# A change to a kernel

A Trainium2 kernel in Tile for eight cores. Each change is traced through the code before it is run; then its result is given, and at the end why.

## The inputs

From the reference program:

~~~python
D_MODEL = 1024
BATCH = 1
SEQ = 1024
DEPTH = 1
CHUNK = 64
Q_BLOCK = 128
A_HEADS = 8
A_HEAD_DIM = 64
B_Q_HEADS = 16
B_KV_HEADS = 2
B_GROUP = B_Q_HEADS // B_KV_HEADS
B_HEAD_DIM = 64
WINDOW = 128
WINDOW_CHUNKS = WINDOW // CHUNK
NUM_BUCKETS = 32
MAX_DISTANCE = 128
TOTAL_HEADS = A_HEADS + B_Q_HEADS
D_FF = 4 * D_MODEL
DEEPNORM_ALPHA = (2 * DEPTH) ** 0.25
DEEPNORM_BETA = (8 * DEPTH) ** -0.25
LN_EPS = 1e-5
NEG_INF = -1e30
A_QK_WIDTH = A_HEADS * 2 * A_HEAD_DIM
A_V_WIDTH = A_HEADS * 2 * A_HEAD_DIM
B_Q_WIDTH = B_Q_HEADS * B_HEAD_DIM
B_KV_WIDTH = B_KV_HEADS * B_HEAD_DIM
IN_WIDTH = 2 * A_QK_WIDTH + A_V_WIDTH + B_Q_WIDTH + 2 * B_KV_WIDTH + 2 * D_MODEL
kernel_name = 'hybrid_diffattn_swa_sink_gated_deepnorm'
_drawn_inputs = setup_float32
def setup_float32(seed: int = 0) -> dict:
    key = jax.random.key(0)
    ks = jax.random.split(key, 24)
    nrm = jax.random.normal
    f_in = D_MODEL ** -0.5
    col_scale = jnp.concatenate([
        jnp.ones((2 * A_QK_WIDTH,)), jnp.full((A_V_WIDTH,), DEEPNORM_BETA),
        jnp.ones((B_Q_WIDTH + B_KV_WIDTH,)), jnp.full((B_KV_WIDTH,), DEEPNORM_BETA),
        jnp.ones((2 * D_MODEL,))]) * f_in
    return {
        'x': nrm(ks[0], (BATCH, SEQ, D_MODEL)),
        'ln_in_g': 1.0 + 0.02 * nrm(ks[1], (D_MODEL,)),
        'ln_in_b': 0.02 * nrm(ks[2], (D_MODEL,)),
        'rel_bias': 0.5 * nrm(ks[3], (NUM_BUCKETS, TOTAL_HEADS)),
        'w_in': nrm(ks[4], (DEPTH, D_MODEL, IN_WIDTH)) * col_scale,
        'lambda_q1': 0.1 * nrm(ks[5], (DEPTH, A_HEAD_DIM)),
        'lambda_k1': 0.1 * nrm(ks[6], (DEPTH, A_HEAD_DIM)),
        'lambda_q2': 0.1 * nrm(ks[7], (DEPTH, A_HEAD_DIM)),
        'lambda_k2': 0.1 * nrm(ks[8], (DEPTH, A_HEAD_DIM)),
        'subln_g': 1.0 + 0.02 * nrm(ks[9], (DEPTH, 2 * A_HEAD_DIM)),
        'sinks': 0.5 * nrm(ks[10], (DEPTH, B_Q_HEADS)),
        'w_branch_a': nrm(ks[11], (DEPTH, A_V_WIDTH, D_MODEL)) * (DEEPNORM_BETA * A_V_WIDTH ** -0.5),
        'w_branch_b': nrm(ks[12], (DEPTH, B_Q_WIDTH, D_MODEL)) * (DEEPNORM_BETA * B_Q_WIDTH ** -0.5),
        'w_out': nrm(ks[13], (DEPTH, D_MODEL, D_MODEL)) * (DEEPNORM_BETA * f_in),
        'ln1_g': 1.0 + 0.02 * nrm(ks[14], (DEPTH, D_MODEL)),
        'ln1_b': 0.02 * nrm(ks[15], (DEPTH, D_MODEL)),
        'w_ff1': nrm(ks[16], (DEPTH, D_MODEL, D_FF)) * (DEEPNORM_BETA * f_in),
        'w_ff2': nrm(ks[17], (DEPTH, D_FF, D_MODEL)) * (DEEPNORM_BETA * D_FF ** -0.5),
        'ln2_g': 1.0 + 0.02 * nrm(ks[18], (DEPTH, D_MODEL)),
        'ln2_b': 0.02 * nrm(ks[19], (DEPTH, D_MODEL)),
    }
def setup_float32(seed=0):
    import zlib
    import numpy as np
    out = dict(_drawn_inputs(seed))
    spreads = {}
    factors = {'lambda_q1': 200.0,
     'lambda_k1': 5.041,
     'lambda_q2': 7.362,
     'lambda_k2': 8.0,
     'subln_g': 26.971,
     'sinks': 200.0,
     'w_branch_b': 14.882,
     'ln1_g': 7.881,
     'ln1_b': 7.885,
     'ln2_g': 24.738,
     'ln2_b': 24.024}
    for name, (base, spread) in spreads.items():
        noise = np.random.default_rng([zlib.crc32(name.encode()), seed]).standard_normal(out[name].shape)
        drawn = base * np.exp(spread * noise) if base else spread * noise
        out[name] = __import__('jax').numpy.asarray(drawn.astype(out[name].dtype))
    for name, factor in factors.items():
        out[name] = (out[name] * factor).astype(out[name].dtype)
    return out
def setup_inputs():
    return {k: jnp.asarray(v).astype(jnp.bfloat16) for k, v in setup_float32(0).items()}
~~~

## The kernel

This version passes the check below.

~~~python
import math
import numpy as np
import concourse.bass as bass
import concourse.tile as tile
from concourse import mybir
F32 = mybir.dt.float32
BF16 = mybir.dt.bfloat16
ACT = mybir.ActivationFunctionType
ALU = mybir.AluOpType
AX = mybir.AxisListType
ALPHA = 2.0 ** 0.25
EPS = 1e-5
NEG = -1e30
GROUPS = [list(range(8))]
def input_shard_spec():
    return {"x": (None, ("core_a", "core_b", "hbm"), None)}
def _onehots():
    starts = [0, 1, 2, 3, 4, 5, 6, 7, 8, 12, 16, 23, 32, 46, 64, 91]
    oh = np.zeros((32, 768), np.float32)
    for t in range(384):
        d = t - 255
        n = abs(d)
        b = max(i for i in range(16) if starts[i] <= n)
        if d > 0:
            b += 16
        oh[b, t] = 1.0
        oh[b, 384 + t] += 1.0
        oh[15, 384 + t] -= 1.0
    return oh
def kernel(tc, ins, outs):
    nc = tc.nc
    x = ins["x"][0]
    w_in = ins["w_in"][0]
    out = outs[0][0]
    pid = nc.sync.partition_id()
    kvh = pid // 4
    from contextlib import ExitStack
    with ExitStack() as es:
        es.enter_context(nc.allow_non_contiguous_dma(reason="small vectors"))
        const = es.enter_context(tc.tile_pool(name="const", bufs=1))
        sb = es.enter_context(tc.tile_pool(name="sb", bufs=1))
        wp = es.enter_context(tc.tile_pool(name="wp", bufs=12))
        xp = es.enter_context(tc.tile_pool(name="xp", bufs=8))
        st = es.enter_context(tc.tile_pool(name="st", bufs=4))
        wk = es.enter_context(tc.tile_pool(name="wk", bufs=2))
        ps = es.enter_context(tc.tile_pool(name="ps", bufs=2, space=bass.MemoryType.PSUM))
        dr = es.enter_context(tc.tile_pool(name="dr", bufs=1, space=bass.MemoryType.DRAM))
        ident = const.tile([128, 128], BF16, name="ident")
        nc.gpsimd.memset(ident[:], 1.0)
        nc.gpsimd.affine_select(out=ident[:], in_=ident[:], compare_op=ALU.is_equal, fill=0.0, base=0, pattern=[[-1, 128]], channel_multiplier=1)
        jrev = const.tile([128, 128], BF16, name="jrev")
        nc.gpsimd.memset(jrev[:], 1.0)
        nc.gpsimd.affine_select(out=jrev[:], in_=jrev[:], compare_op=ALU.is_equal, fill=0.0, base=-127, pattern=[[1, 128]], channel_multiplier=1)
        sel2 = const.tile([128, 4], BF16, name="sel2")
        nc.gpsimd.tensor_add(sel2[:], ident[:, 0:4], ident[:, 64:68])
        sel = const.tile([128, 4, 128], BF16, name="sel")
        nc.gpsimd.tensor_copy(sel[:], sel2[:].unsqueeze(2).to_broadcast([128, 4, 128]))
        epst = const.tile([128, 2], F32, name="epst")
        nc.gpsimd.memset(epst[:], -0.5)
        paced = []
        def pdma(out, in_, depth):
            d = nc.sync.dma_start(out=out, in_=in_)
            if len(paced) >= depth:
                tc.add_manual_dep(d.ins, paced[-depth].ins.name, mybir.DependencyInfo(mybir.DependencyClass.Sync, mybir.DependencyReason.DATA), reason="pace")
            paced.append(d)
            return d
        xt = xp.tile([128, 1024], BF16, name="xt", tag="xt", bufs=4)
        nc.sync.dma_start(out=xt[:], in_=x[:, :])
        gbrow = const.tile([32, 128], BF16, name="gbrow")
        for j, nm in enumerate(["ln_in_g", "ln_in_b"]):
            nc.sync.dma_start(out=gbrow[j * 8:(j + 1) * 8, :], in_=ins[nm].rearrange("(k p) -> k p", p=128))
        tbl = const.tile([32, 3], BF16, name="tbl")
        nc.sync.dma_start(out=tbl[:, 0:1], in_=ins["rel_bias"][:, bass.ds(pid, 1)])
        nc.sync.dma_start(out=tbl[:, 1:3], in_=ins["rel_bias"][:, bass.ds(pid * 2 + 8, 2)])
        oh_d = nc.inline_tensor(_onehots(), name="oh_const")
        oh = const.tile([32, 768], BF16, name="oh")
        nc.gpsimd.dma_start(out=oh[:], in_=oh_d[:])
        for j, nm in enumerate(["ln1_g", "ln1_b"]):
            nc.gpsimd.dma_start(out=gbrow[16 + j * 8:24 + j * 8, :], in_=ins[nm][0].rearrange("(k p) -> k p", p=128))
        wq = sb.tile([128, 8, 960], BF16, name="wq", tag="wqu")
        w_in_k = w_in.rearrange("(k p) n -> p k n", p=128)
        QA, KA, QB, KB, VA, VB, GA, GB = 0, 128, 256, 384, 512, 640, 704, 832
        def load_wq(off, src, n=128):
            pdma(wq[:, :, off:off + n], w_in_k[:, :, bass.ds(src, n)], 2)
        load_wq(QA, pid * 128)
        load_wq(KA, pid * 128 + 1024)
        load_wq(VA, pid * 128 + 2048)
        load_wq(VB, kvh * 64 + 4224, 64)
        load_wq(QB, pid * 128 + 3072)
        load_wq(KB, kvh * 64 + 4096, 64)
        load_wq(KB + 64, kvh * 64 + 4096, 64)
        load_wq(GA, pid * 128 + 4352)
        load_wq(GB, pid * 128 + 5376)
        sink = const.tile([128, 2], BF16, name="sink")
        nc.sync.dma_start(out=sink[:], in_=ins["sinks"][0:1, bass.ds(pid * 2, 2)].to_broadcast([128, 2]))
        lamv = const.tile([128, 4, 64], BF16, name="lamv")
        subg = const.tile([128, 1], BF16, name="subg")
        for j, nm in enumerate(["lambda_q1", "lambda_k1", "lambda_q2", "lambda_k2"]):
            nc.sync.dma_start(out=lamv[:, j, :], in_=ins[nm][0:1, :].to_broadcast([128, 64]))
        nc.sync.dma_start(out=subg[:], in_=ins["subln_g"][0:1, :].rearrange("o p -> p o"))
        bc = {}
        def load_bc(nm):
            bc[nm] = const.tile([128, 1024], BF16, name="bc_" + nm)
            pdma(bc[nm][:], ins[nm][0:1, :].to_broadcast([128, 1024]), 2)
        def wtile():
            return wp.tile([128, 4096], BF16, name="w")
        def load_rows(nm, j):
            w = wtile()
            pdma(w[:].rearrange("p (k n) -> p k n", k=4), ins[nm][0][j * 512:(j + 1) * 512, :].rearrange("(k p) n -> p k n", p=128), 2)
            return w
        wba = [load_rows("w_branch_a", j) for j in range(2)]
        wbb = [load_rows("w_branch_b", j) for j in range(2)]
        wout = [load_rows("w_out", j) for j in range(2)]
        load_bc("ln2_g"); load_bc("ln2_b")
        wf1 = []
        w_ff1_k = ins["w_ff1"][0].rearrange("(k p) n -> p k n", p=128)
        for j in range(8):
            w = wtile()
            pdma(w[:].rearrange("p (k n) -> p k n", k=8), w_ff1_k[:, :, j * 512:(j + 1) * 512], 2)
            wf1.append(w)
        wf2 = [load_rows("w_ff2", j) for j in range(8)]
        vecp = ps.tile([3, 384], F32, name="vecp", tag="mm")
        nc.tensor.matmul(vecp[:], tbl[:], oh[:, 0:384], start=True, stop=True)
        vecp2 = ps.tile([1, 384], F32, name="vecp2", tag="mm")
        nc.tensor.matmul(vecp2[:], tbl[:, 0:1], oh[:, 384:768], start=True, stop=True)
        vec = const.tile([3, 384], BF16, name="vec")
        vecA = const.tile([1, 384], BF16, name="vecA")
        nc.scalar.copy(vec[:], vecp[:])
        nc.scalar.copy(vecA[:], vecp2[:])
        vd = dr.tile([4, 384], BF16, name="vd")
        nc.scalar.dma_start(out=vd[0:3, :], in_=vec[:])
        nc.scalar.dma_start(out=vd[3:4, :], in_=vecA[:])
        bias = const.tile([128, 3, 256], BF16, name="bias")
        for j, row in enumerate([3, 1, 2]):
            base = vd[row:row + 1, 0:1]
            ap = bass.AP(tensor=base.tensor, offset=base.offset, ap=[[1, 128], [1, 256]])
            nc.scalar.dma_start(out=bias[:, j, :], in_=ap)
        nc.gpsimd.memset(bias[64:128, 0, 192:256], NEG)
        for j in (1, 2):
            nc.gpsimd.memset(bias[64:128, j, 0:64], NEG)
            nc.gpsimd.memset(bias[64:128, j, 192:256], NEG)
            nc.gpsimd.memset(bias[0:64, j, 0:128], NEG)
        gb = const.tile([128, 32], F32, name="gb")
        gbp = ps.tile([128, 32], BF16, name="gbp", tag="tp")
        nc.tensor.transpose(gbp[:], gbrow[:], ident[:32, :32])
        nc.vector.tensor_copy(gb[:], gbp[:])
        def late_smalls():
            lp = const.tile([128, 2, 64], F32, name="lp")
            lv = lamv[:].rearrange("p (a b) d -> p a b d", b=2)
            nc.gpsimd.tensor_mul(lp[:], lv[:, :, 0, :], lv[:, :, 1, :])
            ls = const.tile([128, 2], F32, name="ls")
            nc.vector.reduce_sum(ls[:], lp[:], axis=AX.X)
            le = const.tile([128, 2], F32, name="le")
            nc.scalar.activation(le[:], ls[:], ACT.Exp)
            nlam = const.tile([128, 1], F32, name="nlam")
            nc.vector.tensor_sub(nlam[:], le[:, 1:2], le[:, 0:1])
            nc.vector.tensor_scalar_add(nlam[:], nlam[:], -0.2)
            sg = const.tile([128, 1], F32, name="sg")
            nc.vector.tensor_scalar_mul(sg[:], subg[:], 0.8)
            sink4 = const.tile([128, 2, 4], F32, name="sink4")
            nsink4 = const.tile([128, 2, 4], F32, name="nsink4")
            for b in range(4):
                nc.gpsimd.tensor_copy(sink4[:, :, b], sink[:])
            nc.gpsimd.tensor_scalar_mul(nsink4[:], sink4[:], -1.0)
            return nlam, sg, sink4, nsink4
        def ln_stats(halves, eps=EPS):
            s = st.tile([128, 2, 6], F32, name="bst")
            for h in range(2):
                nc.vector.bn_stats(s[:, h, :], halves[h])
            mv = st.tile([128, 2], F32, name="mv")
            nc.vector.bn_aggr(mv[:], s[:].rearrange("p a b -> p (a b)"))
            rs = st.tile([128, 1], F32, name="rs")
            nc.vector.tensor_scalar_add(rs[:], mv[:, 1:2], eps)
            nc.gpsimd.tensor_tensor(rs[:], rs[:], epst[:, 0:1], ALU.pow)
            return mv, rs
        def ln_T(halves, goff, eps, dst):
            mv, rs = ln_stats(halves, eps)
            nmr = st.tile([128, 1], F32, name="nmr")
            nc.vector.scalar_tensor_tensor(nmr[:], mv[:, 0:1], -1.0, rs[:], ALU.mult, ALU.mult)
            ns = [wk.tile([128, 512], BF16, name="lnn%d" % h, bufs=1) for h in range(2)]
            nc.vector.tensor_scalar(ns[0][:], halves[0], mv[:, 0:1], rs[:], ALU.subtract, ALU.mult)
            nc.scalar.activation(ns[1][:], halves[1], ACT.Identity, scale=rs[:], bias=nmr[:])
            for h in range(2):
                tp = ps.tile([128, 4, 128], BF16, name="tpr", tag="tp")
                for k in range(4):
                    nc.tensor.transpose(tp[:, k, :], ns[h][:, k * 128:(k + 1) * 128], ident[:])
                for k in range(4):
                    kk = h * 4 + k
                    if h == 0:
                        nc.vector.tensor_scalar(dst[:, kk, :], tp[:, k, :], gb[:, goff + kk:goff + kk + 1], gb[:, goff + 8 + kk:goff + 9 + kk], ALU.mult, ALU.add)
                    else:
                        nc.scalar.activation(dst[:, kk, :], tp[:, k, :], ACT.Identity, bias=gb[:, goff + 8 + kk:goff + 9 + kk], scale=gb[:, goff + kk:goff + kk + 1])
        hTh = [sb.tile([128, 8, 4, 128], BF16, name="hT%d" % q, tag="big%d" % q) for q in range(2)]
        def h_rhs(k, half):
            return hTh[k // 4][:, half * 4:half * 4 + 4, k % 4, :]
        def h_lhs(k, t):
            return hTh[k // 4][:, t, k % 4, :]
        qaT = sb.tile([128, 1024], BF16, name="qaT", tag="s_qaT")
        kaT = sb.tile([128, 1024], BF16, name="kaT", tag="s_kaT")
        qbT = sb.tile([128, 1024], BF16, name="qbT", tag="s_qbT")
        kbT = sb.tile([128, 1024], BF16, name="kbT", tag="s_kbT")
        va = sb.tile([128, 8, 129], BF16, name="va", tag="s_va")
        nc.gpsimd.memset(va[:, :, 128:129], 1.0)
        vb = sb.tile([128, 8, 65], BF16, name="vb", tag="s_vb")
        nc.gpsimd.memset(vb[:, :, 64:65], 1.0)
        def proj_A():
            pp = [(ps.tile([128, 2, 512], F32, name="pA", tag="S"), qaT, QA, 0.125), (ps.tile([128, 2, 512], F32, name="pA", tag="S"), kaT, KA, None)]
            for q in range(2):
                for p, dst, off, sc in pp:
                    for half in range(2):
                        for k in range(q * 4, q * 4 + 4):
                            nc.tensor.matmul(p[:, half, :], wq[:, k, off:off + 128], h_rhs(k, half), start=(k == 0), stop=(k == 7))
            for p, dst, off, sc in pp:
                for half in range(2):
                    cs = slice(half * 512, half * 512 + 512)
                    if sc:
                        nc.scalar.mul(dst[:, cs], p[:, half, :], sc)
                    else:
                        nc.vector.tensor_copy(dst[:, cs], p[:, half, :])
        def proj_T(half, items):
            cs = slice(half * 512, half * 512 + 512)
            for dst, off, sc in items:
                p = ps.tile([128, 512], F32, name="mm", tag="mm")
                for k in range(8):
                    nc.tensor.matmul(p[:], wq[:, k, off:off + 128], h_rhs(k, half), start=(k == 0), stop=(k == 7))
                if sc:
                    nc.scalar.mul(dst[:, cs], p[:], sc)
                else:
                    nc.vector.tensor_copy(dst[:, cs], p[:])
        def proj_V(half):
            for t in range(4):
                tt = half * 4 + t
                p = ps.tile([128, 512], F32, name="mm", tag="mm")
                for k in range(8):
                    nc.tensor.matmul(p[:, 0:192], h_lhs(k, tt), wq[:, k, VA:VA + 192], start=(k == 0), stop=(k == 7))
                nc.scalar.copy(va[:, tt, 0:128], p[:, 0:128])
                nc.scalar.copy(vb[:, tt, 0:64], p[:, 128:192])
        def gates(half):
            for g, off in ((0, GA), (1, GB)):
                p = ps.tile([128, 512], F32, name="mm", tag="mm")
                for k in range(8):
                    nc.tensor.matmul(p[:], wq[:, k, off:off + 128], h_rhs(k, half), start=(k == 0), stop=(k == 7))
                nc.scalar.activation(e2s[:, half * 4:half * 4 + 4, g, :], p[:].rearrange("p (s t) -> p s t", s=4), ACT.Tanh, scale=0.5)
        e1s = sb.tile([128, 8, 2, 128], BF16, name="e1s")
        e2s = sb.tile([128, 8, 2, 128], BF16, name="e2s")
        nms, mTs = {}, {}
        for key in ("A0", "A1", "B0", "B1"):
            nms[key] = sb.tile([128, 2, 64], BF16, name="nm" + key)
            nc.gpsimd.memset(nms[key][:], 0.0)
        def units_a(i):
            return [(b0, min(4, i + 1 - b0)) for b0 in range(0, i + 1, 4)]
        def max_T(key):
            tp = ps.tile([128, 128], BF16, name="mtp", tag="tp")
            nc.tensor.transpose(tp[:], nms[key][:].rearrange("p a b -> p (a b)"), ident[:])
            mT_ = sb.tile([128, 128], BF16, name="mT" + key)
            nc.vector.tensor_copy(mT_[:], tp[:])
            mTs[key] = mT_
        def max_a(half):
            key = "A%d" % half
            raw = st.tile([128, 2, 4, 2], F32, name="rawA", bufs=1)
            for ii in range(4):
                i = half * 4 + ii
                for u, (j0, nj) in enumerate(units_a(i)):
                    S = ps.tile([128, 2, 512], F32, name="S", tag="S")
                    b0, nb = j0 * 128, nj * 128
                    c0 = max(b0, (i - 1) * 128)
                    hasb = c0 < b0 + nb
                    for m in range(2):
                        nc.tensor.matmul(S[:, m, 0:nb], qaT[m * 64:m * 64 + 64, i * 128:(i + 1) * 128], kaT[m * 64:m * 64 + 64, b0:b0 + nb], start=True, stop=not hasb)
                    if hasb:
                        o = c0 - (i - 1) * 128
                        w = b0 + nb - c0
                        for m in range(2):
                            nc.tensor.matmul(S[:, m, c0 - b0:nb], jrev[:], bias[:, 0, o:o + w], start=False, stop=True)
                    if half == 0:
                        nc.vector.tensor_reduce(nms[key][:, :, ii:ii + 1], S[:, :, 0:nb], axis=AX.X, op=ALU.max, negate=True)
                    else:
                        nc.vector.tensor_reduce(raw[:, :, ii, u:u + 1], S[:, :, 0:nb], axis=AX.X, op=ALU.max, negate=True)
            if half == 1:
                nc.vector.tensor_tensor(nms[key][:, :, 0:4], raw[:, :, :, 0], raw[:, :, :, 1], ALU.min)
            max_T(key)
        def soft_a(i, ss, od):
            half, ii = i // 4, i % 4
            mT_ = mTs["A%d" % half]
            o = ps.tile([128, 2, 129], F32, name="oA", tag="tp")
            pts = []
            for j0, nj in units_a(i):
                S = ps.tile([128, 2, 4, 128], F32, name="ST", tag="S")
                for m in range(2):
                    r = slice(m * 64, m * 64 + 64)
                    nc.tensor.matmul(S[:, m, 0:nj, :], sel[r, ii, :], mT_[r, :].unsqueeze(1).to_broadcast([64, nj, 128]), start=True, stop=False)
                for jj in range(nj):
                    j = j0 + jj
                    near = j >= i - 1
                    for m in range(2):
                        r = slice(m * 64, m * 64 + 64)
                        nc.tensor.matmul(S[:, m, jj, :], kaT[r, j * 128:(j + 1) * 128], qaT[r, i * 128:(i + 1) * 128], start=False, stop=(jj == nj - 1 and not near))
                for jj in range(nj):
                    j = j0 + jj
                    if j >= i - 1:
                        kk = j - (i - 1)
                        for m in range(2):
                            nc.tensor.matmul(S[:, m, jj, :], bias[:, 0, kk * 128:(kk + 1) * 128], jrev[:], start=False, stop=(jj == nj - 1))
                pt = wk.tile([128, 2, 4, 128], BF16, name="P", tag="P", bufs=6)
                nc.scalar.activation(pt[:, :, 0:nj, :], S[:, :, 0:nj, :], ACT.Exp)
                pts.append((j0, nj, pt))
            for m in range(2):
                for j0, nj, pt in pts:
                    for jj in range(nj):
                        j = j0 + jj
                        nc.tensor.matmul(o[:, m, :], pt[:, m, jj, :], va[:, j, :], start=(j == 0), stop=(j == i))
            r2 = st.tile([128, 2], F32, name="r2")
            nc.vector.reciprocal(r2[:], o[:, :, 128])
            c1 = st.tile([128, 1], F32, name="c1")
            nc.vector.tensor_mul(c1[:], r2[:, 1:2], nlam[:])
            t_ = wk.tile([128, 128], F32, name="tt_")
            nc.scalar.activation(t_[:], o[:, 1, 0:128], ACT.Copy, scale=c1[:])
            nc.vector.scalar_tensor_tensor(od[:, ii, :], o[:, 0, 0:128], r2[:, 0:1], t_[:], ALU.mult, ALU.add)
            sq = wk.tile([128, 128], F32, name="sq")
            nc.scalar.activation(sq[:], od[:, ii, :], ACT.Square, accum_out=ss[:, ii:ii + 1])
        def post_a(lo, hi, ss, od):
            half = lo // 4
            n = hi - lo
            a0 = lo % 4
            rr = st.tile([128, 4], F32, name="rr")
            nc.gpsimd.tensor_scalar(rr[:, 0:n], ss[:, a0:a0 + n], 1.0 / 128, EPS, ALU.mult, ALU.add)
            nc.gpsimd.tensor_tensor(rr[:, 0:n], rr[:, 0:n], epst[:, 0:1].to_broadcast([128, n]), ALU.pow)
            y = wk.tile([128, 4, 128], BF16, name="y")
            yp = ps.tile([128, 4, 128], BF16, name="yp", tag="tp")
            for a in range(n):
                nc.vector.tensor_scalar_mul(y[:, a, :], od[:, a0 + a, :], rr[:, a:a + 1])
                nc.tensor.transpose(yp[:, a, :], y[:, a, :], ident[:])
            nc.vector.tensor_scalar_mul(e1s[:, lo:hi, 0, :], yp[:, 0:n, :], sg[:])
        esB = {}
        def max_b(half):
            key = "B%d" % half
            raw = st.tile([128, 2, 4], F32, name="rawB", bufs=2)
            for pp in range(2):
                pr = half * 2 + pp
                S = ps.tile([128, 2, 2, 256], F32, name="Sb", tag="S")
                for b in range(2):
                    i = pr * 2 + b
                    o = 128 if i == 0 else 0
                    k0 = (i - 1) * 128 + o
                    for h in range(2):
                        nc.tensor.matmul(S[:, h, b, o:256], jrev[:], bias[:, 1 + h, o:256], start=True, stop=False)
                    for h in range(2):
                        nc.tensor.matmul(S[:, h, b, o:256], qbT[h * 64:h * 64 + 64, i * 128:(i + 1) * 128], kbT[h * 64:h * 64 + 64, k0:(i + 1) * 128], start=False, stop=True)
                if pr == 0:
                    nc.vector.tensor_reduce(raw[:, :, 0:1], S[:, :, 0:1, 128:256], axis=AX.X, op=ALU.max, negate=True)
                    nc.vector.tensor_reduce(raw[:, :, 1:2], S[:, :, 1:2, :], axis=AX.X, op=ALU.max, negate=True)
                else:
                    nc.vector.tensor_reduce(raw[:, :, pp * 2:pp * 2 + 2], S[:], axis=AX.X, op=ALU.max, negate=True)
            nc.vector.tensor_tensor(nms[key][:, :, 0:4], raw[:], nsink4[:], ALU.min)
            es_ = st.tile([128, 2, 4], F32, name="esb%d" % half, bufs=1)
            nc.gpsimd.tensor_add(es_[:], nms[key][:, :, 0:4], sink4[:])
            nc.scalar.activation(es_[:], es_[:], ACT.Exp)
            esB[half] = es_
            max_T(key)
        def soft_b(pr):
            half, p0 = pr // 2, (pr % 2) * 2
            mT_ = mTs["B%d" % half]
            S = ps.tile([128, 2, 2, 2, 128], F32, name="STb", tag="S")
            lo = [1 if pr * 2 + b == 0 else 0 for b in range(2)]
            for b in range(2):
                for h in range(2):
                    r = slice(h * 64, h * 64 + 64)
                    nc.tensor.matmul(S[:, h, b, lo[b]:2, :], sel[r, p0 + b, :], mT_[r, :].unsqueeze(1).to_broadcast([64, 2 - lo[b], 128]), start=(b == 0), stop=False)
            for b in range(2):
                i = pr * 2 + b
                for kk in range(lo[b], 2):
                    j = i - 1 + kk
                    for h in range(2):
                        r = slice(h * 64, h * 64 + 64)
                        nc.tensor.matmul(S[:, h, b, kk, :], kbT[r, j * 128:(j + 1) * 128], qbT[r, i * 128:(i + 1) * 128], start=False, stop=False)
            for h in range(2):
                for kk in range(2):
                    for b in range(2):
                        if kk >= lo[b]:
                            nc.tensor.matmul(S[:, h, b, kk, :], bias[:, 1 + h, kk * 128:(kk + 1) * 128], jrev[:], start=False, stop=(kk == 1 and b == 1))
            pt = wk.tile([128, 2, 2, 2, 128], BF16, name="Pb", tag="P", bufs=6)
            if pr == 0:
                nc.scalar.activation(pt[:, :, 0, 1, :], S[:, :, 0, 1, :], ACT.Exp)
                nc.scalar.activation(pt[:, :, 1, :, :], S[:, :, 1, :, :], ACT.Exp)
            else:
                nc.scalar.activation(pt[:], S[:], ACT.Exp)
            o = ps.tile([128, 2, 2, 65], F32, name="ob", tag="tp")
            for h in range(2):
                for b in range(2):
                    for kk in range(lo[b], 2):
                        nc.tensor.matmul(o[:, b, h, :], pt[:, h, b, kk, :], vb[:, pr * 2 + b - 1 + kk, :], start=(kk == lo[b]), stop=(kk == 1))
            den = st.tile([128, 2, 2], F32, name="den")
            nc.vector.tensor_tensor(den[:], o[:, :, :, 64], esB[half][:, :, p0:p0 + 2].rearrange("p h b -> p b h"), ALU.add)
            nc.vector.reciprocal(den[:], den[:])
            yb = wk.tile([128, 2, 2, 64], BF16, name="yb")
            yp = ps.tile([128, 2, 128], BF16, name="ybp", tag="tp")
            nc.vector.tensor_tensor(yb[:], o[:, :, :, 0:64], den[:].unsqueeze(3).to_broadcast([128, 2, 2, 64]), ALU.mult)
            for b in range(2):
                nc.tensor.transpose(yp[:, b, :], yb[:, b, :, :].rearrange("p h d -> p (h d)"), ident[:])
            nc.scalar.copy(e1s[:, pr * 2:pr * 2 + 2, 1, :], yp[:])
        B_IT = [(qbT, QB, 0.125), (kbT, KB, None)]
        hOwn = sb.tile([128, 8, 128], BF16, name="hOwn")
        hTs = sb.tile([128, 8, 128], BF16, name="hTs")
        ln_T([xt[:, 0:512], xt[:, 512:1024]], 0, EPS, hOwn)
        with tc.collective(replica_groups=GROUPS, shared_outs=[t[:] for t in hTh], sems=2) as cc:
            for q in range(2):
                cc.remote_dma_broadcast_einops(hTh[q][:].rearrange("p r k t -> p r (k t)"), hOwn[:, q * 4:q * 4 + 4, :].rearrange("p k t -> p (k t)"), remote_sem=cc.sems[q], repeat="R p c -> S p R c")
            for q in range(2):
                cc.wait_inc(cc.sems[q], 16, acquire=[hTh[q][:]])
        nc.gpsimd.tensor_scalar_mul(hTs[:], hOwn[:], 2.0 * ALPHA)
        nlam, sg, sink4, nsink4 = late_smalls()
        proj_A()
        max_a(0)
        proj_V(0)
        max_a(1)
        proj_V(1)
        ods = [wk.tile([128, 4, 128], F32, name="od") for _ in range(2)]
        sss = [st.tile([128, 4], F32, name="ssA") for _ in range(2)]
        for i in range(4):
            soft_a(i, sss[0], ods[0])
        proj_T(0, B_IT)
        proj_T(1, B_IT)
        post_a(0, 4, sss[0], ods[0])
        max_b(0)
        max_b(1)
        for i in range(4, 8):
            soft_a(i, sss[1], ods[1])
        for pr in range(2):
            soft_b(pr)
        post_a(4, 8, sss[1], ods[1])
        for pr in range(2, 4):
            soft_b(pr)
        e1r = xp.tile([128, 8, 2, 128], BF16, name="e1r", tag="xt", bufs=4)
        e2r = xp.tile([128, 8, 2, 128], BF16, name="e2r", tag="xt", bufs=4)
        def a2a(dst, src):
            with tc.collective(replica_groups=GROUPS, shared_outs=[dst[:]], sems=1) as cc:
                (recv,) = cc.sems
                cc.remote_dma_broadcast_einops(dst[:].rearrange("p r a t -> p r (a t)"), src[:].rearrange("p s a t -> p (s a t)"), remote_sem=recv, rearrange="R p (S t) -> S p R t")
                cc.wait_inc(recv, 16, acquire=[dst[:]])
        a2a(e1r, e1s)
        gates(0)
        gates(1)
        a2a(e2r, e2s)
        mTh = [sb.tile([128, 4, 128], BF16, name="mTh%d" % h, tag=("s_qaT", "s_kaT")[h]) for h in range(2)]
        accs = {}
        for br, wts in ((0, wba), (1, wbb)):
            for h in range(2):
                acc = ps.tile([128, 4, 128], F32, name="acc%d%d" % (br, h), tag=("mm", "tp")[br])
                for d in range(4):
                    for k in range(8):
                        c0 = (k % 4) * 1024 + (h * 4 + d) * 128
                        nc.tensor.matmul(acc[:, d, :], wts[k // 4][:, c0:c0 + 128], e1r[:, k, br, :], start=(k == 0), stop=(k == 7))
                accs[br, h] = acc
        tA = xp.tile([128, 8, 128], F32, name="tA", tag="xt", bufs=4)
        for h in range(2):
            nc.vector.scalar_tensor_tensor(tA[:, h * 4:h * 4 + 4, :], e2r[:, h * 4:h * 4 + 4, 0, :], 1.0, accs[0, h][:], ALU.add, ALU.mult)
        for h in range(2):
            tB = wk.tile([128, 4, 128], F32, name="tB", tag="P", bufs=6)
            nc.vector.scalar_tensor_tensor(tB[:], e2r[:, h * 4:h * 4 + 4, 1, :], 1.0, accs[1, h][:], ALU.add, ALU.mult)
            nc.vector.tensor_add(mTh[h][:], tB[:], tA[:, h * 4:h * 4 + 4, :])
        accO = [ps.tile([128, 512], F32, name="accO%d" % n, tag="S") for n in range(2)]
        for q in range(2):
            for n in range(2):
                for k in range(q * 4, q * 4 + 4):
                    nc.tensor.matmul(accO[n][:], mTh[q][:, k % 4, :], wout[q][:, (k % 4) * 1024 + n * 512:(k % 4) * 1024 + n * 512 + 512], start=(k == 0), stop=(k == 7))
                if q == 0:
                    for k in range(4):
                        nc.tensor.matmul(accO[n][:, k * 128:(k + 1) * 128], hTs[:, n * 4 + k, :], ident[:], start=False, stop=False)
        h1T = sb.tile([128, 8, 128], BF16, name="h1T", tag="s_kbT")
        ln_T([a[:] for a in accO], 16, 4.0 * EPS, h1T)
        h1s = sb.tile([128, 8, 128], BF16, name="h1s", tag="s_qbT")
        nc.gpsimd.tensor_scalar_mul(h1s[:], h1T[:], ALPHA)
        uT = sb.tile([128, 32, 128], BF16, name="uT", tag="wqu")
        for j in range(8):
            p = ps.tile([128, 512], F32, name="mm", tag="mm")
            for f in range(4):
                for k in range(8):
                    nc.tensor.matmul(p[:, f * 128:(f + 1) * 128], wf1[j][:, k * 512 + f * 128:k * 512 + (f + 1) * 128], h1T[:, k, :], start=(k == 0), stop=(k == 7))
            rl = wk.tile([128, 512], BF16, name="rl", tag="P", bufs=6)
            nc.scalar.activation(rl[:], p[:], ACT.Relu)
            nc.vector.scalar_tensor_tensor(uT[:, j * 4:(j + 1) * 4, :].rearrange("p a b -> p (a b)"), p[:], 0.0, rl[:], ALU.max, ALU.mult)
        acc2 = [ps.tile([128, 512], F32, name="acc2%d" % n, tag="S") for n in range(2)]
        def ff2(f, n):
            nc.tensor.matmul(acc2[n][:], uT[:, f, :], wf2[f // 4][:, (f % 4) * 1024 + n * 512:(f % 4) * 1024 + n * 512 + 512], start=(f == 0), stop=(f == 31))
        for f in range(28):
            for n in range(2):
                ff2(f, n)
                if f == 0:
                    for k in range(4):
                        nc.tensor.matmul(acc2[n][:, k * 128:(k + 1) * 128], h1s[:, n * 4 + k, :], ident[:], start=False, stop=False)
        for n in range(2):
            for f in range(28, 32):
                ff2(f, n)
        mv, rs = ln_stats([a[:] for a in acc2])
        o1 = xp.tile([128, 1024], F32, name="o1", tag="xt", bufs=4)
        obs, evs = [], []
        for n in range(2):
            sl = slice(n * 512, (n + 1) * 512)
            nc.vector.scalar_tensor_tensor(o1[:, sl], acc2[n][:], mv[:, 0:1], bc["ln2_g"][:, sl], ALU.subtract, ALU.mult)
        for n in range(2):
            sl = slice(n * 512, (n + 1) * 512)
            ob = sb.tile([128, 512], BF16, name="ob%d" % n, tag=("s_vb", "s_qaT")[n])
            nc.vector.scalar_tensor_tensor(ob[:], o1[:, sl], rs[:], bc["ln2_b"][:, sl], ALU.mult, ALU.add)
            obs.append(ob)
            evs.append(sb.tile([128, 8, 512], BF16, name="ev%d" % n, tag="big%d" % n))
        with tc.collective(replica_groups=GROUPS, shared_outs=[e[:] for e in evs], sems=2) as cc:
            for n in range(2):
                cc.remote_dma_broadcast_einops(evs[n][:], obs[n][:], remote_sem=cc.sems[n], repeat="R p c -> S p R c")
            for n in range(2):
                cc.wait_inc(cc.sems[n], 16, acquire=[evs[n][:]])
        ov = out.rearrange("(r p) f -> p r f", p=128)
        for n in range(2):
            nc.sync.dma_start(out=ov[:, :, n * 512:(n + 1) * 512], in_=evs[n][:])
~~~

## The check

Each version is built for the chip and then run in the instruction-level simulator with its race detector on. The run must end, and the outputs must be finite and agree with the reference within bounds. A version can fail by a data race, a semaphore race, a deadlock, NaN or inf, wrong values, a read of memory that it has not written, or a refusal by the build. The simulator fills memory that was never written with NaN and refuses most reads of bytes that still belong to an earlier tile. Tile gives a tile its slot at its first write; tiles of one tag take their slots in the order in which the code first writes them, while other ready work may be reordered; a deadlock over slots is found when the kernel is built.

## Change 1, to the kernel above

~~~diff
--- before.py
+++ after.py
@@ -24,8 +24,7 @@
         if d > 0:
             b += 16
         oh[b, t] = 1.0
-        oh[b, 384 + t] += 1.0
-        oh[15, 384 + t] -= 1.0
+        oh[15, 384 + t] = -1.0
     return oh
 def kernel(tc, ins, outs):
     nc = tc.nc
@@ -66,17 +65,18 @@
             return d
         xt = xp.tile([128, 1024], BF16, name="xt", tag="xt", bufs=4)
         nc.sync.dma_start(out=xt[:], in_=x[:, :])
-        gbrow = const.tile([32, 128], BF16, name="gbrow")
+        gbrow = [const.tile([16, 128], BF16, name="gbrow%d" % q) for q in range(2)]
         for j, nm in enumerate(["ln_in_g", "ln_in_b"]):
-            nc.sync.dma_start(out=gbrow[j * 8:(j + 1) * 8, :], in_=ins[nm].rearrange("(k p) -> k p", p=128))
+            nc.sync.dma_start(out=gbrow[0][j * 8:(j + 1) * 8, :], in_=ins[nm].rearrange("(k p) -> k p", p=128))
         tbl = const.tile([32, 3], BF16, name="tbl")
         nc.sync.dma_start(out=tbl[:, 0:1], in_=ins["rel_bias"][:, bass.ds(pid, 1)])
         nc.sync.dma_start(out=tbl[:, 1:3], in_=ins["rel_bias"][:, bass.ds(pid * 2 + 8, 2)])
+        tblA = const.tile([32, 3], BF16, name="tblA")
+        nc.gpsimd.memset(tblA[:], 0.0)
+        nc.gpsimd.tensor_copy(tblA[:, 0:1], tbl[:, 0:1])
         oh_d = nc.inline_tensor(_onehots(), name="oh_const")
         oh = const.tile([32, 768], BF16, name="oh")
         nc.gpsimd.dma_start(out=oh[:], in_=oh_d[:])
-        for j, nm in enumerate(["ln1_g", "ln1_b"]):
-            nc.gpsimd.dma_start(out=gbrow[16 + j * 8:24 + j * 8, :], in_=ins[nm][0].rearrange("(k p) -> k p", p=128))
         wq = sb.tile([128, 8, 960], BF16, name="wq", tag="wqu")
         w_in_k = w_in.rearrange("(k p) n -> p k n", p=128)
         QA, KA, QB, KB, VA, VB, GA, GB = 0, 128, 256, 384, 512, 640, 704, 832
@@ -84,6 +84,21 @@
             pdma(wq[:, :, off:off + n], w_in_k[:, :, bass.ds(src, n)], 2)
         load_wq(QA, pid * 128)
         load_wq(KA, pid * 128 + 1024)
+        bias = const.tile([128, 3, 256], BF16, name="bias")
+        def load_bias():
+            base = vd[0:1, 0:1]
+            pdma(bias[:], bass.AP(tensor=base.tensor, offset=base.offset, ap=[[1, 128], [384, 3], [1, 256]]), 2)
+        dr_w = []
+        vecp = ps.tile([3, 384], F32, name="vecp", tag="mm")
+        nc.tensor.matmul(vecp[:], tbl[:], oh[:, 0:384], start=True, stop=False)
+        nc.tensor.matmul(vecp[:], tblA[:], oh[:, 384:768], start=False, stop=True)
+        vec = const.tile([3, 384], BF16, name="vec")
+        nc.scalar.copy(vec[:], vecp[:])
+        vd = dr.tile([3, 384], BF16, name="vd")
+        nc.gpsimd.dma_start(out=vd[:], in_=vec[:])
+        for j, nm in enumerate(["ln1_g", "ln1_b"]):
+            nc.sync.dma_start(out=gbrow[1][j * 8:(j + 1) * 8, :], in_=ins[nm][0].rearrange("(k p) -> k p", p=128))
+        load_bias()
         load_wq(VA, pid * 128 + 2048)
         load_wq(VB, kvh * 64 + 4224, 64)
         load_wq(QB, pid * 128 + 3072)
@@ -119,31 +134,18 @@
             pdma(w[:].rearrange("p (k n) -> p k n", k=8), w_ff1_k[:, :, j * 512:(j + 1) * 512], 2)
             wf1.append(w)
         wf2 = [load_rows("w_ff2", j) for j in range(8)]
-        vecp = ps.tile([3, 384], F32, name="vecp", tag="mm")
-        nc.tensor.matmul(vecp[:], tbl[:], oh[:, 0:384], start=True, stop=True)
-        vecp2 = ps.tile([1, 384], F32, name="vecp2", tag="mm")
-        nc.tensor.matmul(vecp2[:], tbl[:, 0:1], oh[:, 384:768], start=True, stop=True)
-        vec = const.tile([3, 384], BF16, name="vec")
-        vecA = const.tile([1, 384], BF16, name="vecA")
-        nc.scalar.copy(vec[:], vecp[:])
-        nc.scalar.copy(vecA[:], vecp2[:])
-        vd = dr.tile([4, 384], BF16, name="vd")
-        nc.scalar.dma_start(out=vd[0:3, :], in_=vec[:])
-        nc.scalar.dma_start(out=vd[3:4, :], in_=vecA[:])
-        bias = const.tile([128, 3, 256], BF16, name="bias")
-        for j, row in enumerate([3, 1, 2]):
-            base = vd[row:row + 1, 0:1]
-            ap = bass.AP(tensor=base.tensor, offset=base.offset, ap=[[1, 128], [1, 256]])
-            nc.scalar.dma_start(out=bias[:, j, :], in_=ap)
         nc.gpsimd.memset(bias[64:128, 0, 192:256], NEG)
         for j in (1, 2):
             nc.gpsimd.memset(bias[64:128, j, 0:64], NEG)
             nc.gpsimd.memset(bias[64:128, j, 192:256], NEG)
             nc.gpsimd.memset(bias[0:64, j, 0:128], NEG)
-        gb = const.tile([128, 32], F32, name="gb")
-        gbp = ps.tile([128, 32], BF16, name="gbp", tag="tp")
-        nc.tensor.transpose(gbp[:], gbrow[:], ident[:32, :32])
-        nc.vector.tensor_copy(gb[:], gbp[:])
+        gbs = []
+        for q in range(2):
+            g_ = const.tile([128, 16], F32, name="gb%d" % q)
+            gbp = ps.tile([128, 16], BF16, name="gbp", tag="tp")
+            nc.tensor.transpose(gbp[:], gbrow[q][:], ident[:16, :16])
+            nc.vector.tensor_copy(g_[:], gbp[:])
+            gbs.append(g_)
         def late_smalls():
             lp = const.tile([128, 2, 64], F32, name="lp")
             lv = lamv[:].rearrange("p (a b) d -> p a b d", b=2)
@@ -170,10 +172,9 @@
             mv = st.tile([128, 2], F32, name="mv")
             nc.vector.bn_aggr(mv[:], s[:].rearrange("p a b -> p (a b)"))
             rs = st.tile([128, 1], F32, name="rs")
-            nc.vector.tensor_scalar_add(rs[:], mv[:, 1:2], eps)
-            nc.gpsimd.tensor_tensor(rs[:], rs[:], epst[:, 0:1], ALU.pow)
+            nc.gpsimd.tensor_scalar(rs[:], mv[:, 1:2], eps, -0.5, ALU.add, ALU.pow)
             return mv, rs
-        def ln_T(halves, goff, eps, dst):
+        def ln_T(halves, gb, eps, dst):
             mv, rs = ln_stats(halves, eps)
             nmr = st.tile([128, 1], F32, name="nmr")
             nc.vector.scalar_tensor_tensor(nmr[:], mv[:, 0:1], -1.0, rs[:], ALU.mult, ALU.mult)
@@ -187,9 +188,9 @@
                 for k in range(4):
                     kk = h * 4 + k
                     if h == 0:
-                        nc.vector.tensor_scalar(dst[:, kk, :], tp[:, k, :], gb[:, goff + kk:goff + kk + 1], gb[:, goff + 8 + kk:goff + 9 + kk], ALU.mult, ALU.add)
+                        nc.vector.tensor_scalar(dst[:, kk, :], tp[:, k, :], gb[:, kk:kk + 1], gb[:, 8 + kk:9 + kk], ALU.mult, ALU.add)
                     else:
-                        nc.scalar.activation(dst[:, kk, :], tp[:, k, :], ACT.Identity, bias=gb[:, goff + 8 + kk:goff + 9 + kk], scale=gb[:, goff + kk:goff + kk + 1])
+                        nc.scalar.activation(dst[:, kk, :], tp[:, k, :], ACT.Identity, bias=gb[:, 8 + kk:9 + kk], scale=gb[:, kk:kk + 1])
         hTh = [sb.tile([128, 8, 4, 128], BF16, name="hT%d" % q, tag="big%d" % q) for q in range(2)]
         def h_rhs(k, half):
             return hTh[k // 4][:, half * 4:half * 4 + 4, k % 4, :]
@@ -324,7 +325,7 @@
             a0 = lo % 4
             rr = st.tile([128, 4], F32, name="rr")
             nc.gpsimd.tensor_scalar(rr[:, 0:n], ss[:, a0:a0 + n], 1.0 / 128, EPS, ALU.mult, ALU.add)
-            nc.gpsimd.tensor_tensor(rr[:, 0:n], rr[:, 0:n], epst[:, 0:1].to_broadcast([128, n]), ALU.pow)
+            nc.gpsimd.tensor_scalar(rr[:, 0:n], rr[:, 0:n], -0.5, None, ALU.pow)
             y = wk.tile([128, 4, 128], BF16, name="y")
             yp = ps.tile([128, 4, 128], BF16, name="yp", tag="tp")
             for a in range(n):
@@ -401,7 +402,7 @@
         B_IT = [(qbT, QB, 0.125), (kbT, KB, None)]
         hOwn = sb.tile([128, 8, 128], BF16, name="hOwn")
         hTs = sb.tile([128, 8, 128], BF16, name="hTs")
-        ln_T([xt[:, 0:512], xt[:, 512:1024]], 0, EPS, hOwn)
+        ln_T([xt[:, 0:512], xt[:, 512:1024]], gbs[0], EPS, hOwn)
         with tc.collective(replica_groups=GROUPS, shared_outs=[t[:] for t in hTh], sems=2) as cc:
             for q in range(2):
                 cc.remote_dma_broadcast_einops(hTh[q][:].rearrange("p r k t -> p r (k t)"), hOwn[:, q * 4:q * 4 + 4, :].rearrange("p k t -> p (k t)"), remote_sem=cc.sems[q], repeat="R p c -> S p R c")
@@ -452,12 +453,15 @@
                         nc.tensor.matmul(acc[:, d, :], wts[k // 4][:, c0:c0 + 128], e1r[:, k, br, :], start=(k == 0), stop=(k == 7))
                 accs[br, h] = acc
         tA = xp.tile([128, 8, 128], F32, name="tA", tag="xt", bufs=4)
+        brm = tc.manual_schedule(engines={mybir.EngineType.DVE})
+        brm.__enter__()
         for h in range(2):
             nc.vector.scalar_tensor_tensor(tA[:, h * 4:h * 4 + 4, :], e2r[:, h * 4:h * 4 + 4, 0, :], 1.0, accs[0, h][:], ALU.add, ALU.mult)
         for h in range(2):
             tB = wk.tile([128, 4, 128], F32, name="tB", tag="P", bufs=6)
             nc.vector.scalar_tensor_tensor(tB[:], e2r[:, h * 4:h * 4 + 4, 1, :], 1.0, accs[1, h][:], ALU.add, ALU.mult)
             nc.vector.tensor_add(mTh[h][:], tB[:], tA[:, h * 4:h * 4 + 4, :])
+        brm.__exit__(None, None, None)
         accO = [ps.tile([128, 512], F32, name="accO%d" % n, tag="S") for n in range(2)]
         for q in range(2):
             for n in range(2):
@@ -467,7 +471,7 @@
                     for k in range(4):
                         nc.tensor.matmul(accO[n][:, k * 128:(k + 1) * 128], hTs[:, n * 4 + k, :], ident[:], start=False, stop=False)
         h1T = sb.tile([128, 8, 128], BF16, name="h1T", tag="s_kbT")
-        ln_T([a[:] for a in accO], 16, 4.0 * EPS, h1T)
+        ln_T([a[:] for a in accO], gbs[1], 4.0 * EPS, h1T)
         h1s = sb.tile([128, 8, 128], BF16, name="h1s", tag="s_qbT")
         nc.gpsimd.tensor_scalar_mul(h1s[:], h1T[:], ALPHA)
         uT = sb.tile([128, 32, 128], BF16, name="uT", tag="wqu")
~~~

### Trace

1. Hunks in order.
 - `_onehots`: columns 384–767 keep only row 15, now −1.
 - `gbrow` becomes two [16,128] tiles. `tblA` [32,3] is new on GpSimd. The ln1 loads leave the GpSimd queue.
 - `bias`, `vecp`, `vec`, `vd`, the ln1 loads (now on sync) and a paced `load_bias` move between `load_wq(KA…)` and `load_wq(VA…)`. `vecp` is now an accumulating pair in tag "mm", and `vd` is [3,384].
 - The old block with `vecp2`, `vecA` and three bias DMAs goes. `gb` becomes `gbs`, with two transposes in tag "tp".
 - `ln_stats` and `post_a` use GpSimd `tensor_scalar` with pow. `ln_T` takes a `gb` tile in place of `goff`.
 - A DVE `manual_schedule` surrounds the branch combine.

2. Bias values. Before, row 3 of `vd` was tbl[b,0] − tbl[15,0], through +1 at b and −1 at 15. Now the first matmul gives `vecp[0,t]` = tbl[b,0]. The second adds `tblA[15,0]`·(−1), and `tblA[:, 0:1]` is copied from `tbl[:, 0:1]`. At t=255, d=0 and b=0, giving tbl[0]−tbl[15]. At t=0, d=−255 and b=15, giving 0, as before. At t=383, d=128 and b=31, giving tbl[31]−tbl[15]. Rows 1 and 2 meet `tblA` columns 1:3, zeroed by `nc.gpsimd.memset(tblA[:], 0.0)`, so nothing is added. Both sums are fp32 in PSUM and round to bf16 once, at `nc.scalar.copy(vec[:], vecp[:])`. The values agree.

3. Accumulation flags. The first `vecp` matmul has start=True and the second start=False, over the same 3 partitions and 384 columns. The Trainium skill's PSUM page says the first clears the bank's bits in the written quadrant and sets them for its columns, and the second adds where they are set. No other group opens in that bank: two live tiles of "mm" hold separate slots. 384 fp32 is 1536 bytes, inside one bank. lhsT [32,3] and rhs [32,384] both start at partition 0.

4. `load_bias` addressing. The source is offset p + 384·j + c. First element 0; middle, p=64, j=1, c=128, is 576; last is 127+768+255 = 1150, below 3·384 = 1152. Destination [128,3,256] matches [128],[3],[256]. The old loop put rows 3, 1, 2 in j=0, 1, 2; now row 0 holds the A vector and rows 1, 2 the B heads, so j maps directly. The source is DRAM, so the rule that partitions come only from dim 0 binds only the destination, whose dim 0 is the partition. Overlapping source reads are allowed.

5. Is the DRAM read ordered after the write? `vd` is written by `nc.gpsimd.dma_start(out=vd[:], in_=vec[:])` and read on the sync queue. Different queues give no order of their own, so a semaphore is needed. The hand-built AP carries `base.tensor` of the tile, and its range falls within the bytes written earlier in code order, so the access history yields the read-after-write. The closure looks up `vd` when called; `load_bias()` stands after the assignment, so there is no unbound name. `dr_w` is an unused list.

6. Could the paced chain lock? With depth 2, `load_bias` waits for QA, VA for KA, VB for `load_bias`. `load_bias` also needs `vd` ← `vec` ← `vecp` ← `tbl`, `tblA`, `oh`. The `tbl` loads are traced on sync before the weights; `oh` is a GpSimd DMA; `tblA` needs `tbl` only. None depends on a later paced DMA. All edges point backwards in code order, and "mm" has a free slot for its first tile. No cycle.

7. Bias masks. The `memset(bias[64:128, …], NEG)` lines remain after `load_bias()` in code, so each waits on the DMA that fills the tile. Their partition starts are 0 and 64, as before. `max_a` and `soft_a` read later.

8. `gbs`. Rows 0–7 are g and 8–15 b in each `gbrow[q]`. The transpose [16,128] → [128,16] uses `ident[:16, :16]`; 16 bf16 elements are an even contiguous run, so the pairing rule for 2-byte transposes is met. `ln_T` reads `gb[:, kk:kk + 1]` and `gb[:, 8 + kk:9 + kk]` for kk 0…7; last index 15. The calls pass `gbs[0]` for the input norm and `gbs[1]` for ln1, which received `ln1_g` and `ln1_b`.
 Do names in a one-buffer pool collide? `ns` is also a comprehension with distinct names, no tag and `bufs=1`, so likely the name makes the tag.
 The "tp" order is gbp, gbp, tpr, tpr. The second gbp needs only the unpaced ln1 loads and is freed by a vector copy, so the two tpr tiles obtain slots.

9. pow. `nc.gpsimd.tensor_scalar(rs[:], mv[:, 1:2], eps, -0.5, ALU.add, ALU.pow)` gives (var+eps)^−0.5, what add followed by pow with `epst` gave. `mv`, `rs`, `rr` are SBUF, so GpSimd touches no PSUM. pow on GpSimd was already used by the tensor form, and two-immediate `tensor_scalar` there already by `rr`. Whether the tensor_scalar form admits pow the Trainium skill does not say. The in-place `rr` statement reads and writes the same [128,n] elements on the same partitions, each core its own, after a tracked predecessor. `epst` is written and no longer read, which is harmless.

10. `manual_schedule`. The DVE order inside is tA0, tA1, tB0, add0, tB1, add1. Inputs: `e2r` from the second exchange; `accs[0,*]` in "mm", `accs[1,*]` in "tp". All four accumulators are complete without any of these DVE results, each tag having two slots. `tB` uses "P" with six slots, whose earlier readers are attention matmuls already traced. `mTh` takes the slots of `qaT` and `kaT`, last read by `soft_a`. `tA` is the fourth tile of "xt", with four buffers. So the code order can always proceed. The body of `manual_schedule` is not printed; nothing shown implies that it drops dependencies.

11. Space. `vecA` (768 B) goes; one extra `gbrow` row set (256 B) and a 6 B `tblA` arrive. The const pool does not grow.

12. Weighing. No step leaves a fault. The riskiest new access is the sync-queue read of `vd`, closed by the tile-based AP lying inside the bytes that `nc.gpsimd.dma_start(out=vd[:], …)` wrote. The remaining doubt is the builder's view of pow in `tensor_scalar` and of `manual_schedule`. The forecast is that the version should pass.

Verdict before the run: it passes the check (chance of passing: 87 in 100).

### Result

The version was refused by the build.

~~~text
AssertionError: tensor_scalar on nc.gpsimd: op0=add and op1=pow must each be one of bypass, add, subtract, mult, max, min, is_equal, is_gt, is_ge, is_le, is_lt, the Pool engine's TENSOR_SCALAR op set (neuron-cc: NCC_IXCG966 "Instruction engine check failed (Pool)"; a bit-vector op pair is a Vector-engine-only form there, NCC_IBIR766). not_equal and the bit-vector ops run on nc.vector.tensor_scalar; divide, pow, mod and abs_max on neither engine's tensor_scalar
~~~

## Trying a fix

The build refuses a `tensor_scalar` on `nc.gpsimd` with op0=add and op1=pow: pow is outside the op set that the message lists for the Pool engine's form. The pair belongs to `nc.gpsimd.tensor_scalar(rs[:], mv[:, 1:2], eps, -0.5, ALU.add, ALU.pow)` in `ln_stats`, first reached through `ln_T` on `xt`. The change wrote it in place of an add on Vector and a GpSimd `tensor_tensor` with pow. The message also rules out pow in Vector's `tensor_scalar`, so moving the line there is no cure. `post_a` holds the same slip, with pow as its first op. The repair has to supply pow through the `tensor_tensor` form, which passed before, with `epst` as the exponent: it is still allocated and set to -0.5. The rest of the change stays.

~~~diff
--- before.py
+++ after.py
@@ -173,5 +173,6 @@
             nc.vector.bn_aggr(mv[:], s[:].rearrange("p a b -> p (a b)"))
             rs = st.tile([128, 1], F32, name="rs")
-            nc.gpsimd.tensor_scalar(rs[:], mv[:, 1:2], eps, -0.5, ALU.add, ALU.pow)
+            nc.vector.tensor_scalar_add(rs[:], mv[:, 1:2], eps)
+            nc.gpsimd.tensor_tensor(rs[:], rs[:], epst[:, 0:1], ALU.pow)
             return mv, rs
         def ln_T(halves, gb, eps, dst):
@@ -326,5 +327,5 @@
             rr = st.tile([128, 4], F32, name="rr")
             nc.gpsimd.tensor_scalar(rr[:, 0:n], ss[:, a0:a0 + n], 1.0 / 128, EPS, ALU.mult, ALU.add)
-            nc.gpsimd.tensor_scalar(rr[:, 0:n], rr[:, 0:n], -0.5, None, ALU.pow)
+            nc.gpsimd.tensor_tensor(rr[:, 0:n], rr[:, 0:n], epst[:, 0:1].to_broadcast([128, n]), ALU.pow)
             y = wk.tile([128, 4, 128], BF16, name="y")
             yp = ps.tile([128, 4, 128], BF16, name="yp", tag="tp")
~~~

Both pow lines return to forms that the passing kernel already built and ran, and no other `tensor_scalar` uses pow. `epst` is written before either reader, and no tile is added, so space does not change. What remains is that the refusal may have hidden a later fault: the `load_bias` read of `vd`, or `manual_schedule` around the branch combine. Their values, ranges and order hold on recounting, so a pass is likely. Chance of passing: 86 in 100.

The patched version passed the check.

The pass confirms that pow in the `tensor_scalar` form was the fault and that nothing behind it fails the check. The patch cures the fault for the check; it was not run on a chip. It gives up the change's shorter pow forms and puts the add in `ln_stats` back on Vector; the rest of the change stays. No run tested the `post_a` hunk alone, so its need rests on the message's rule.

## Why change 1 failed

The deciding rule comes from the build's message: an op is admitted per engine and instruction form, and both ops of a Pool `tensor_scalar` have to be in its set. Before the change, the exponent was the tensor `epst` and pow ran in `tensor_tensor`, so the rule never met it. The two-immediate form served only `ALU.mult, ALU.add` on `rr`, both in the set.

On a chip. The build refuses this version, so no program exists and nothing reaches a chip.

The trace in hindsight. Step 9 went wrong. It raised the doubt whether the `tensor_scalar` form admits pow, and still let the step pass. Its support was that pow ran in `tensor_tensor` and that `rr` used a two-immediate `tensor_scalar`. That joins two different instructions. Step 12's "No step leaves a fault" was therefore false; it named the doubt, and the verdict still gave 87 in 100.

The printed code held a warning. The first kernel filled `epst` with −0.5 and spent a separate `tensor_tensor` on each pow, although in `ln_stats` one two-op `tensor_scalar` would have been shorter. That suggests a limit without proving one; the exact op list came with the message.

Step 11's conclusion holds: it counts `vecA`, the extra 256 bytes of `gbrow` and `tblA`, and the `gb` tiles that it leaves out keep 128 bytes in total before padding. Steps 2, 4, 5, 6, 8 and 10 reach conclusions that agree with the run: the patched version keeps the bias, `vd`, `gbs` and `manual_schedule` changes and passes.

To carry over. When a change puts an ALU op into a GpSimd `tensor_scalar`, as first or second op, check it against the Pool `tensor_scalar` op set, which lacks pow; its use in `tensor_tensor` proves nothing. Check every statement rewritten in this way, since the build stops at the first.
